# MoE expert weight streaming: separate SBUF regions, semaphores and prefetch points for gate-up and down weights, with matching load and wait schedules on the sync and tensor engines

A Trainium2 kernel in raw Bass, reviewed for correctness before it was run.

## The reference

~~~python
import math
import jax, jax.numpy as jnp
from jax import lax
import numpy as np
D_MODEL = 1024
BATCH = 1
SEQ = 128
DEPTH = 2
DEC_BATCH = 1
DEC_SEQ = 256
PAST_LEN = 128
GRID_W = 64
Q_BLOCK = 128
RET_CHUNK = 128
ROPE_BASE = 10000.0
EPS = 1e-6
MLA_HEADS = 8
MLA_NOPE = 64
MLA_ROPE = 32
MLA_V = 64
MLA_Q_LORA = 384
MLA_KV_LORA = 256
GQA_HEADS = 8
GQA_KV_HEADS = 2
GQA_HD = 64
RET_HEADS = 4
RET_DK = 64
RET_DV = 128
DIFF_HEADS = 4
DIFF_D = 64
DIFF_DV = 128
N_BRANCH = 4
BRANCH_W = 512
N_EXPERTS = 32
TOP_K = 4
N_GROUPS = 4
TOPK_GROUPS = 2
EXPERT_FF = 256
SHARED_FF = 256
ROUTE_SCALE = 2.5
IN_COLS = (MLA_Q_LORA + MLA_KV_LORA + MLA_ROPE
           + (GQA_HEADS + 2 * GQA_KV_HEADS) * GQA_HD
           + RET_HEADS * (2 * RET_DK + 2 * RET_DV)
           + DIFF_HEADS * (4 * DIFF_D + DIFF_DV)
           + N_BRANCH * D_MODEL)
kernel_name = "hybrid_diffusion_prefix_trunk_step"
def rms_norm(x, g):
    xf = x.astype(jnp.float32)
    y = xf * lax.rsqrt(jnp.mean(xf * xf, axis=-1, keepdims=True) + EPS)
    return (y * g.astype(jnp.float32)).astype(x.dtype)
def head_group_norm(o, g):
    mu = jnp.mean(o, axis=-1, keepdims=True)
    oc = o - mu
    y = oc * lax.rsqrt(jnp.mean(oc * oc, axis=-1, keepdims=True) + EPS)
    B, T = o.shape[:2]
    return y.reshape(B, T, -1) * g.astype(jnp.float32)
def _rope_1d(x, pos):
    half = x.shape[-1] // 2
    freq = ROPE_BASE ** (-jnp.arange(half, dtype=jnp.float32) / half)
    ang = pos.astype(jnp.float32)[:, None] * freq[None, :]
    shape = (1, pos.shape[0]) + (1,) * (x.ndim - 3) + (half,)
    cos = jnp.cos(ang).reshape(shape)
    sin = jnp.sin(ang).reshape(shape)
    xf = x.astype(jnp.float32)
    x1, x2 = xf[..., :half], xf[..., half:]
    return jnp.concatenate([x1 * cos - x2 * sin, x2 * cos + x1 * sin], axis=-1).astype(x.dtype)
def axial_rope(x, row, col):
    r = x.shape[-1] // 2
    return jnp.concatenate([_rope_1d(x[..., :r], row), _rope_1d(x[..., r:], col)], axis=-1)
def _attend_block(q, k, v, scale):
    s = jnp.einsum('bqkrd,bskd->bkrqs', q, k).astype(jnp.float32) * scale
    p = jax.nn.softmax(s, axis=-1).astype(v.dtype)
    return jnp.einsum('bkrqs,bske->bqkre', p, v)
def attend(q, k, v, scale):
    B, T = q.shape[:2]
    nb = T // Q_BLOCK
    qb = jnp.moveaxis(q.reshape((B, nb, Q_BLOCK) + q.shape[2:]), 1, 0)
    ob = lax.map(lambda qi: _attend_block(qi, k, v, scale), qb)
    return jnp.moveaxis(ob, 0, 1).reshape((B, T) + ob.shape[3:])
def retention_scan(q, k, v, log_gamma, s0):
    B, T, H, dk = q.shape
    dv = v.shape[-1]
    C = RET_CHUNK
    n = T // C
    f32 = jnp.float32
    idx = jnp.arange(C, dtype=f32)
    lg = log_gamma.astype(f32)[:, None]
    dist = idx[:, None] - idx[None, :]
    dmask = jnp.where(dist[None] >= 0, jnp.exp(lg[..., None] * jnp.maximum(dist, 0.0)[None]), 0.0)
    q_dec = jnp.exp(lg * (idx + 1.0)).T[None, :, :, None]
    k_dec = jnp.exp(lg * (C - 1.0 - idx)).T[None, :, :, None]
    chunk_dec = jnp.exp(lg[:, 0] * C)[None, :, None, None]
    qc = jnp.swapaxes(q.astype(f32).reshape(B, n, C, H, dk), 0, 1)
    kc = jnp.swapaxes(k.astype(f32).reshape(B, n, C, H, dk), 0, 1)
    vc = jnp.swapaxes(v.astype(f32).reshape(B, n, C, H, dv), 0, 1)
    def step(S, xs):
        qi, ki, vi = xs
        inner = jnp.einsum('bhij,bjhe->bihe', jnp.einsum('bihd,bjhd->bhij', qi, ki) * dmask[None], vi)
        cross = jnp.einsum('bihd,bhde->bihe', qi, S) * q_dec
        S_new = S * chunk_dec + jnp.einsum('bjhd,bjhe->bhde', ki * k_dec, vi)
        return S_new, inner + cross
    S, out = lax.scan(step, s0.astype(f32), (qc, kc, vc))
    return jnp.swapaxes(out, 0, 1).reshape(B, T, H, dv), S
def _split_cols(z):
    sizes = (MLA_Q_LORA, MLA_KV_LORA, MLA_ROPE,
             GQA_HEADS * GQA_HD, GQA_KV_HEADS * GQA_HD, GQA_KV_HEADS * GQA_HD,
             RET_HEADS * RET_DK, RET_HEADS * RET_DK, RET_HEADS * RET_DV, RET_HEADS * RET_DV,
             DIFF_HEADS * 2 * DIFF_D, DIFF_HEADS * 2 * DIFF_D, DIFF_HEADS * DIFF_DV,
             N_BRANCH * D_MODEL)
    offs = []
    acc = 0
    for s in sizes[:-1]:
        acc += s
        offs.append(acc)
    return jnp.split(z, offs, axis=-1)
def token_mixers(h, lp, lam_init, ctx, row, col):
    B, T, _ = h.shape
    dt = h.dtype
    latent = ctx is not None
    (cq, ckv, kpe, gq, gk, gv, rq, rk, rv, rg, dq, dk, dv, gl) = _split_cols(h @ lp['w_in'])
    qm = (rms_norm(cq, lp['g_mla_q']) @ lp['w_mla_uq']).reshape(B, T, MLA_HEADS, MLA_NOPE + MLA_ROPE)
    q_nope, q_pe = qm[..., :MLA_NOPE], qm[..., MLA_NOPE:]
    ckv = rms_norm(ckv, lp['g_mla_kv'])
    if latent:
        q_pe = axial_rope(q_pe, row, col)
        kpe_lat = axial_rope(kpe[:, :, None, :], row, col)[:, :, 0]
        ckv_all = jnp.concatenate([ctx['mla_ckv'].astype(dt), ckv], axis=1)
        kpe_all = jnp.concatenate([ctx['mla_kpe'].astype(dt), kpe_lat], axis=1)
    else:
        ckv_all, kpe_all = ckv, kpe
    S = ckv_all.shape[1]
    kv = (ckv_all @ lp['w_mla_ukv']).reshape(B, S, MLA_HEADS, MLA_NOPE + MLA_V)
    k_m = jnp.concatenate([kv[..., :MLA_NOPE],
                           jnp.broadcast_to(kpe_all[:, :, None, :], (B, S, MLA_HEADS, MLA_ROPE))], axis=-1)
    q_m = jnp.concatenate([q_nope, q_pe], axis=-1)[:, :, :, None, :]
    o_mla = attend(q_m, k_m, kv[..., MLA_NOPE:], (MLA_NOPE + MLA_ROPE) ** -0.5).reshape(B, T, BRANCH_W)
    gq = rms_norm(gq.reshape(B, T, GQA_HEADS, GQA_HD), lp['g_gqa_q'])
    gk = rms_norm(gk.reshape(B, T, GQA_KV_HEADS, GQA_HD), lp['g_gqa_k'])
    gv = gv.reshape(B, T, GQA_KV_HEADS, GQA_HD)
    if latent:
        gq = axial_rope(gq, row, col)
        gk_all = jnp.concatenate([ctx['gqa_k'].astype(dt), axial_rope(gk, row, col)], axis=1)
        gv_all = jnp.concatenate([ctx['gqa_v'].astype(dt), gv], axis=1)
    else:
        gk_all, gv_all = gk, gv
    o_gqa = attend(gq.reshape(B, T, GQA_KV_HEADS, GQA_HEADS // GQA_KV_HEADS, GQA_HD),
                   gk_all, gv_all, GQA_HD ** -0.5).reshape(B, T, BRANCH_W)
    rq = rq.reshape(B, T, RET_HEADS, RET_DK)
    rk = rk.reshape(B, T, RET_HEADS, RET_DK) * (RET_DK ** -0.5)
    rv = rv.reshape(B, T, RET_HEADS, RET_DV)
    lg = jax.nn.log_sigmoid(lp['ret_decay'].astype(jnp.float32))
    if latent:
        s_f0, s_b0 = ctx['ret'][:, 0], ctx['ret'][:, 1]
    else:
        s_f0 = jnp.zeros((B, RET_HEADS, RET_DK, RET_DV), jnp.float32)
        s_b0 = s_f0
    o_f, s_f = retention_scan(rq, rk, rv, lg[0], s_f0)
    o_b, s_b = retention_scan(jnp.flip(rq, 1), jnp.flip(rk, 1), jnp.flip(rv, 1), lg[1], s_b0)
    o_r = (head_group_norm(o_f + jnp.flip(o_b, 1), lp['g_ret'])
           * jax.nn.silu(rg.astype(jnp.float32))).astype(dt)
    dq = dq.reshape(B, T, DIFF_HEADS, 2, DIFF_D)
    dk = dk.reshape(B, T, DIFF_HEADS, 2, DIFF_D)
    dv = dv.reshape(B, T, DIFF_HEADS, DIFF_DV)
    if latent:
        dq = axial_rope(dq, row, col)
        dk_all = jnp.concatenate([ctx['diff_k'].astype(dt), axial_rope(dk, row, col)], axis=1)
        dv_all = jnp.concatenate([ctx['diff_v'].astype(dt), dv], axis=1)
    else:
        dk_all, dv_all = dk, dv
    lam_p = lp['diff_lambda'].astype(jnp.float32)
    lam = jnp.exp(jnp.sum(lam_p[0] * lam_p[1])) - jnp.exp(jnp.sum(lam_p[2] * lam_p[3])) + lam_init
    sc = DIFF_D ** -0.5
    a1 = attend(dq[:, :, :, 0:1, :], dk_all[:, :, :, 0, :], dv_all, sc)
    a2 = attend(dq[:, :, :, 1:2, :], dk_all[:, :, :, 1, :], dv_all, sc)
    o_d = (a1.astype(jnp.float32) - lam * a2.astype(jnp.float32))[:, :, :, 0, :]
    o_d = (rms_norm(o_d, lp['g_diff']) * (1.0 - lam_init)).reshape(B, T, BRANCH_W).astype(dt)
    br = jnp.stack([o_mla, o_gqa, o_r, o_d], axis=2)
    gates = jax.nn.sigmoid(gl.reshape(B, T, N_BRANCH, D_MODEL))
    merged = jnp.sum(gates * jnp.einsum('btnw,nwd->btnd', br, lp['w_br']), axis=2)
    out = merged @ lp['w_out']
    if latent:
        return out, None
    new_ret = jnp.stack([s_f, s_b], axis=1).astype(dt)
    return out, (ckv, kpe, gk, gv, dk, dv, new_ret)
def moe(h, lp):
    B, T, D = h.shape
    t = h.reshape(B * T, D)
    scores = jax.nn.sigmoid((t @ lp['w_router']).astype(jnp.float32))
    sel = scores + lp['b_router'].astype(jnp.float32)
    sel_g = sel.reshape(-1, N_GROUPS, N_EXPERTS // N_GROUPS)
    grp = jnp.sum(lax.top_k(sel_g, 2)[0], axis=-1)
    _, gidx = lax.top_k(grp, TOPK_GROUPS)
    gmask = jnp.any(gidx[:, :, None] == jnp.arange(N_GROUPS)[None, None, :], axis=1)
    masked = jnp.where(gmask[:, :, None], sel_g, -jnp.inf).reshape(-1, N_EXPERTS)
    _, eidx = lax.top_k(masked, TOP_K)
    w = jnp.take_along_axis(scores, eidx, axis=-1)
    w = w / jnp.sum(w, axis=-1, keepdims=True) * ROUTE_SCALE
    combine = jnp.sum(jax.nn.one_hot(eidx, N_EXPERTS, dtype=jnp.float32) * w[..., None], axis=1)
    gu = jnp.einsum('nd,edf->nef', t, lp['w_exp_gu'])
    a = jax.nn.silu(gu[..., :EXPERT_FF]) * gu[..., EXPERT_FF:]
    a = (a * combine[..., None].astype(a.dtype)).reshape(-1, N_EXPERTS * EXPERT_FF)
    routed = a @ lp['w_exp_down'].reshape(N_EXPERTS * EXPERT_FF, D_MODEL)
    sgu = t @ lp['w_sh_gu']
    shared = (jax.nn.silu(sgu[:, :SHARED_FF]) * sgu[:, SHARED_FF:]) @ lp['w_sh_down']
    return (routed + shared).reshape(B, T, D)
def trunk_layer(x, cvec, l, lp, ctx, row, col):
    mod = jax.nn.silu(cvec) @ lp['w_mod'] + lp['b_mod']
    sh1, sc1, g1, sh2, sc2, g2 = jnp.split(mod[:, None, :], 6, axis=-1)
    lam_init = 0.8 - 0.6 * math.exp(-0.3 * l)
    h = rms_norm(x, lp['g_pre1']) * (1.0 + sc1) + sh1
    m, new_cache = token_mixers(h, lp, lam_init, ctx, row, col)
    x = x + g1 * rms_norm(m, lp['g_post1'])
    h = rms_norm(x, lp['g_pre2']) * (1.0 + sc2) + sh2
    x = x + g2 * rms_norm(moe(h, lp), lp['g_post2'])
    return x, new_cache
def setup_inputs(seed: int = 0) -> dict:
    key = jax.random.key(seed)
    ks = iter(jax.random.split(key, 48))
    f32 = jnp.float32
    def nrm(shape, scale=1.0):
        return jax.random.normal(next(ks), shape, f32) * scale
    def gain(shape):
        return 1.0 + 0.02 * jax.random.normal(next(ks), shape, f32)
    L = DEPTH
    D = D_MODEL
    decay_base = jnp.log(2.0 ** (5.0 + jnp.arange(RET_HEADS, dtype=f32)) - 1.0)
    return {
        'x_prompt': nrm((BATCH, SEQ, D)),
        'x_sample': nrm((DEC_BATCH, DEC_SEQ, D)),
        'cache_mla_ckv': nrm((DEC_BATCH, L, PAST_LEN, MLA_KV_LORA)),
        'cache_mla_kpe': nrm((DEC_BATCH, L, PAST_LEN, MLA_ROPE)),
        'cache_gqa_k': nrm((DEC_BATCH, L, PAST_LEN, GQA_KV_HEADS, GQA_HD)),
        'cache_gqa_v': nrm((DEC_BATCH, L, PAST_LEN, GQA_KV_HEADS, GQA_HD)),
        'cache_diff_k': nrm((DEC_BATCH, L, PAST_LEN, DIFF_HEADS, 2, DIFF_D)),
        'cache_diff_v': nrm((DEC_BATCH, L, PAST_LEN, DIFF_HEADS, DIFF_DV)),
        'state_ret': nrm((DEC_BATCH, L, 2, RET_HEADS, RET_DK, RET_DV), 0.5),
        'c': nrm((DEC_BATCH, D)),
        'c_ctx': nrm((D,)),
        'w_mod': nrm((L, D, 6 * D), 0.5 * D ** -0.5),
        'b_mod': nrm((L, 6 * D), 0.02),
        'g_pre1': gain((L, D)),
        'g_post1': gain((L, D)),
        'g_pre2': gain((L, D)),
        'g_post2': gain((L, D)),
        'w_in': nrm((L, D, IN_COLS), D ** -0.5),
        'g_mla_q': gain((L, MLA_Q_LORA)),
        'w_mla_uq': nrm((L, MLA_Q_LORA, MLA_HEADS * (MLA_NOPE + MLA_ROPE)), MLA_Q_LORA ** -0.5),
        'g_mla_kv': gain((L, MLA_KV_LORA)),
        'w_mla_ukv': nrm((L, MLA_KV_LORA, MLA_HEADS * (MLA_NOPE + MLA_V)), MLA_KV_LORA ** -0.5),
        'g_gqa_q': gain((L, GQA_HD)),
        'g_gqa_k': gain((L, GQA_HD)),
        'ret_decay': decay_base + nrm((L, 2, RET_HEADS), 0.05),
        'g_ret': gain((L, RET_HEADS * RET_DV)),
        'diff_lambda': nrm((L, 4, DIFF_D), 0.1),
        'g_diff': gain((L, DIFF_DV)),
        'w_br': nrm((L, N_BRANCH, BRANCH_W, D), BRANCH_W ** -0.5),
        'w_out': nrm((L, D, D), D ** -0.5),
        'w_router': nrm((L, D, N_EXPERTS), D ** -0.5),
        'b_router': nrm((L, N_EXPERTS), 0.01),
        'w_exp_gu': nrm((L, N_EXPERTS, D, 2 * EXPERT_FF), D ** -0.5),
        'w_exp_down': nrm((L, N_EXPERTS, EXPERT_FF, D), EXPERT_FF ** -0.5),
        'w_sh_gu': nrm((L, D, 2 * SHARED_FF), D ** -0.5),
        'w_sh_down': nrm((L, SHARED_FF, D), SHARED_FF ** -0.5),
    }
def reference(x_prompt, x_sample, cache_mla_ckv, cache_mla_kpe, cache_gqa_k, cache_gqa_v,
              cache_diff_k, cache_diff_v, state_ret, c, c_ctx,
              w_mod, b_mod, g_pre1, g_post1, g_pre2, g_post2, w_in,
              g_mla_q, w_mla_uq, g_mla_kv, w_mla_ukv, g_gqa_q, g_gqa_k,
              ret_decay, g_ret, diff_lambda, g_diff, w_br, w_out,
              w_router, b_router, w_exp_gu, w_exp_down, w_sh_gu, w_sh_down):
    T_lat = x_sample.shape[1]
    rows = T_lat // GRID_W
    rr, cc = jnp.meshgrid(jnp.arange(rows), jnp.arange(GRID_W), indexing='ij')
    row, col = rr.reshape(-1), cc.reshape(-1)
    yp, ys = x_prompt, x_sample
    l_ckv, l_kpe, l_gk, l_gv, l_dk, l_dv, l_ret = [], [], [], [], [], [], []
    for l in range(DEPTH):
        lp = {
            'w_mod': w_mod[l], 'b_mod': b_mod[l],
            'g_pre1': g_pre1[l], 'g_post1': g_post1[l], 'g_pre2': g_pre2[l], 'g_post2': g_post2[l],
            'w_in': w_in[l],
            'g_mla_q': g_mla_q[l], 'w_mla_uq': w_mla_uq[l], 'g_mla_kv': g_mla_kv[l], 'w_mla_ukv': w_mla_ukv[l],
            'g_gqa_q': g_gqa_q[l], 'g_gqa_k': g_gqa_k[l],
            'ret_decay': ret_decay[l], 'g_ret': g_ret[l],
            'diff_lambda': diff_lambda[l], 'g_diff': g_diff[l],
            'w_br': w_br[l], 'w_out': w_out[l],
            'w_router': w_router[l], 'b_router': b_router[l],
            'w_exp_gu': w_exp_gu[l], 'w_exp_down': w_exp_down[l],
            'w_sh_gu': w_sh_gu[l], 'w_sh_down': w_sh_down[l],
        }
        yp, (n_ckv, n_kpe, n_gk, n_gv, n_dk, n_dv, n_ret) = trunk_layer(yp, c_ctx[None, :], l, lp, None, None, None)
        l_ckv.append(n_ckv); l_kpe.append(n_kpe); l_gk.append(n_gk); l_gv.append(n_gv)
        l_dk.append(n_dk); l_dv.append(n_dv); l_ret.append(n_ret)
        ctx = {
            'mla_ckv': cache_mla_ckv[:, l], 'mla_kpe': cache_mla_kpe[:, l],
            'gqa_k': cache_gqa_k[:, l], 'gqa_v': cache_gqa_v[:, l],
            'diff_k': cache_diff_k[:, l], 'diff_v': cache_diff_v[:, l],
            'ret': state_ret[:, l],
        }
        ys, _ = trunk_layer(ys, c, l, lp, ctx, row, col)
    new_mla_ckv = jnp.stack(l_ckv, axis=1)
    new_mla_kpe = jnp.stack(l_kpe, axis=1)
    new_gqa_k = jnp.stack(l_gk, axis=1)
    new_gqa_v = jnp.stack(l_gv, axis=1)
    new_diff_k = jnp.stack(l_dk, axis=1)
    new_diff_v = jnp.stack(l_dv, axis=1)
    new_state_ret = jnp.stack(l_ret, axis=1)
    return (yp, ys, new_mla_ckv, new_mla_kpe, new_gqa_k, new_gqa_v, new_diff_k, new_diff_v, new_state_ret)
_drawn_inputs = setup_inputs
def setup_inputs(seed=0):
    import zlib
    import numpy as np
    out = dict(_drawn_inputs(seed))
    spreads = {}
    factors = {'g_post2': 2.853, 'g_mla_q': 8.0, 'g_mla_kv': 2.842, 'g_gqa_q': 8.0}
    for name, (base, spread) in spreads.items():
        noise = np.random.default_rng([zlib.crc32(name.encode()), seed]).standard_normal(out[name].shape)
        drawn = base * np.exp(spread * noise) if base else spread * noise
        out[name] = __import__('jax').numpy.asarray(drawn.astype(out[name].dtype))
    for name, factor in factors.items():
        out[name] = (out[name] * factor).astype(out[name].dtype)
    return out
~~~

## The kernel before

This version passed the check below.

Parts that the change does not touch are left out, as marked.

~~~python
import math
from contextlib import ExitStack
import numpy as np
import concourse.bass as bass
from concourse import mybir
P = 128
D = 1024
KD = D // P
T = 3
DEPTH = 2
F32 = mybir.dt.float32
U32 = mybir.dt.uint32
ALU = mybir.AluOpType
ACT = mybir.ActivationFunctionType
AX = mybir.AxisListType.X
EPS = 1e-6
C = 512
Q_LORA, KV_LORA, M_ROPE, M_NOPE, M_V, M_HEADS = 384, 256, 32, 64, 64, 8
M_HD = M_NOPE + M_ROPE
HALF = M_HEADS // 2
HD, G_HEADS, G_KV = 64, 8, 2
R_HEADS, R_DK, R_DV = 4, 64, 128
F_HEADS, F_DV = 4, 128
NE, TOPK, NG, TOPG, FF = 32, 4, 4, 2, 256
EG = NE // NG
ROUTE_SCALE = 2.5
NBR = 4
BW = 512
SEG = {}
# ... lines 30 to 35 left out
ZC = _at
SEGS = list(SEG)
Z_CQ, Z_CKV, Z_KPE = 0, Q_LORA, Q_LORA + KV_LORA
Z_GQ, Z_GK = SEG["gq"][0], SEG["gkv"][0]
Z_GV = Z_GK + G_KV * HD
Z_RQ = SEG["rqk"][0]
Z_RK = Z_RQ + R_HEADS * R_DK
Z_RV, Z_RG = SEG["rv"][0], SEG["rg"][0]
Z_DQ, Z_DK, Z_DV = SEG["dq"][0], SEG["dk"][0], SEG["dv"][0]
OUT_COLS = [Z_CQ, Z_GQ, Z_RQ, Z_DQ]
Z_MERGED = Z_RV
Z_M = Z_DQ
GAIN = {}
# ... lines 49 to 52 left out
GAINS = _at
K_ID, K_DF, K_DB, K_MF, K_MB, K_C64 = 0, 128, 256, 384, 512, 640
K_S64, K_C32, K_S32, K_POS, K_IOTA, K_N = 768, 896, 960, 1024, 1028, 1060
RANK_COLS = NE * NE
# ... lines 57 to 109 left out
MAPS = attention_maps()
def plan_jobs():
# ... lines 112 to 191 left out
    jobs.add(("route",), "act")
    jobs.add(("gu", "s", 0), "dve")
    for t in range(T):
        if t == T - 1:
            jobs.add(("place",), "dve")
        if t + 1 < T:
            jobs.add(("gu", "s", t + 1), "dve")
        jobs.add(("aT", "s", t), "act")
        jobs.add(("y", "s", t, 0), "dve")
        jobs.add(("y", "s", t, 1), "dve")
    for i in range(2):
        for h in range(2):
            jobs.add(("xt", i, h), ("act", "dve")[h], BANK_XT + h)
    jobs.add(("gu", 0), "dve", BANK_GU)
    return jobs
CHOICES = T * P * TOPK
MORE = (CHOICES - 1) // (P + 1)
assert T == 3 and MORE == 11
NT = NE + MORE + 1
BANK_XT, BANK_GU, BANK_AT, BANK_Y = 0, 2, 4, 5
STEP = (("xt0", "act"), ("xt1", "dve"), ("gu", "dve"), ("aT", "act"), ("y0", "act"), ("y1", "dve"))
TURN_JOBS, TURN_TAKEN = 2 * len(STEP), 6
JOBS = plan_jobs()
FILLS = ([("mod", m) for m in range(12)] + [("z", s) for s in SEGS] + [("uq",), ("ukv",)]
         + [f for n in range(NBR) for c in range(2) for f in (("gl", n, c), ("br", n, c))] + [("out", 0), ("out", 1)])
SLOTS = 3
SLOT = KD * C
FILL = {key: i for i, key in enumerate(FILLS)}
def last_user(key):
    if key[0] == "mod":
        return key
    return {"uq": ("qm", 1, T - 1), "ukv": ("kv", 1, 3)}.get(key[0], (*key, T - 1))
MAX_AT = {}
for _g in ("ma", "mb", "g", "d"):
    for _m in MAPS[_g]:
        for _key in ((("S1", *_m), ("S2", *_m)) if _g == "d" else (_m,)):
            MAX_AT[_key] = len(MAX_AT) + 1
GATES = [(n, c, t) for n in range(NBR) for c in range(2) for t in range(T)]
N_PARAMS = 21
ESLOT = SLOTS * SLOT // 2
def trunk(nc, a):
    J = JOBS
    with ExitStack() as ctx:
        def sb(name, n, parts=P):
            return ctx.enter_context(nc.sbuf_tensor(name, [parts, n], F32))
        const = sb("const", K_N)
        x = sb("x", T * D)
        hT = sb("hT", KD * T * P)
        zf = sb("zf", 13824)
        W = sb("W", SLOTS * SLOT)
        silT = sb("silT", KD * 2)
        gains = sb("gains", GAINS)
        wr = sb("wr", KD * NE)
        brt = sb("brt", NE)
        gpre = sb("gpre", 2 * KD)
# ... lines 247 to 270 left out
        c_dv = sb("c_dv", F_HEADS * F_DV)
        state0 = sb("state0", R_HEADS * R_DV)
        kdup = sb("kdup", 4 * G_KV * 2 * HD)
        rtmp = sb("rtmp", (G_HEADS + G_KV) * HD)
        psum = ctx.enter_context(nc.psum_tensor("psum", [P, 8, C], F32))
        names = ["psum_filled", "act_emptied", "dve_emptied", "params_in", "bmod_in",
                 "x_squared", "var_ready", "head_rs", "earlier_in", "root_ready", "xn_ready", "modT_ready",
                 "gp_ready", "dve_link", "act_link", "pool_link", "cq_ready", "ckv_ready",
                 "gqa_ready", "kdup_ready", "diff_roped", "qm_roped", "km_ready", "max_ready",
                 "pd_ready", "lam_ready", "absx_ready", "expx_ready", "u_ready", "ln_ready", "lg_ready",
                 "dec_ready", "qkfb_ready", "masks_raw", "mask_ready", "state_ready", "state_out", "ro_ready",
                 "do_ready", "gate_ready", "merged_ready", "m_squared", "x_ready", "chosen_ready", "slots_ready", "ones_ready", "gathers", "sp_steps", "table_reset", "slots_out", "table_in", "rows_out", "tables_ready", "summed", "silu_ready",
                 "lam_dots", "lam_exps", "head_normed"]
        names += ["gates_out", "gates_in", "cache_out"] + [f"{n}{i}" for n in ("x_landed", "y_written", "index_copied") for i in range(2)]
        names += [f"y_landed{i}" for i in range(6)]
        landed_names = [f"w_landed{i}" for i in range(SLOTS)] + ["e_landed0", "e_landed1"]
        sems = [nc.alloc_semaphore(n) for n in names + landed_names]
        S = dict(zip(names + landed_names, sems))
        const_in = nc.alloc_semaphore("const_in")
        silc_in = nc.alloc_semaphore("silc_in")
        silc_ready = nc.alloc_semaphore("silc_ready")
        y_out = nc.alloc_semaphore("y_out")
        zeros_ready = nc.alloc_semaphore("zeros_ready")
        zeros_out = nc.alloc_semaphore("zeros_out")
        def cview(at, n):
            return const[:, at:at + n]
        ident = cview(K_ID, P)
        xv = x[:, :].rearrange("p (t n) -> p t n", t=T)
        hTv = hT[:, :].rearrange("p (k n) -> p k n", k=KD)
        z = zf[:, 0:T * ZC].rearrange("p (t n) -> p t n", t=T)
        modrow = zf[0:2, 0:6 * D]
# ... lines 302 to 323 left out
        AT = [r.rearrange("p (h n) -> p h n", h=R_HEADS) for r in (PTb[:, 0:512], Pb[:, 0:512], Pb[:, 512:1024])]
# ... lines 325 to 346 left out
        tokens = vm[:, 1068:1068 + NT].bitcast(U32)
        index = vm[:, 1120:1122].bitcast(U32)
        expert_f, expert_u = vm[:, 1124:1124 + NT], vm[:, 1172:1172 + NT].bitcast(U32)
        turns_f, turns_u = vm[:, 1220:1221], vm[:, 1221:1222].bitcast(U32)
        ones = vm[:, 1232:1360]
        iota = const[:, K_IOTA:K_IOTA + NE]
        earlier = vm[:, 0:RANK_COLS]
        before = earlier.rearrange("p (i j) -> p i j", i=NE)
        rt = Pb[:, :].rearrange("p (s t e) -> p s t e", s=12, t=T)
        R_EXP, R_SC, R_SEL, R_RANK, R_COMB, R_MSEL, R_TOP, R_GRP, R_POS, R_SLOT, R_TMP, R_ROW = range(12)
        def slot(i):
            return W[:, (i % SLOTS) * SLOT:(i % SLOTS + 1) * SLOT]
        def weights(key, k, n):
            return slot(FILL[key])[:, 0:k * n].rearrange("p (k n) -> p k n", k=k)
        def expert_gu(s):
            return W[:, s * ESLOT:s * ESLOT + SLOT].rearrange("p (k n) -> p k n", k=KD)
        def expert_dn(s):
            return W[:, s * ESLOT + SLOT:(s + 1) * ESLOT].rearrange("p (k n) -> p k n", k=2)
        def landed(key):
            i = FILL[key]
            return S[f"w_landed{i % SLOTS}"], 16 * (i // SLOTS + 1)
        def filled(key):
            return S["psum_filled"], J.filled(key)
        def emptied(key):
            return S["act_emptied" if J.taker[key] == "act" else "dve_emptied"], J.rank[key]
        def bank(key, n=C, parts=slice(0, P)):
            return psum[parts, J.bank(key), 0:n]
        def rows(ap, l):
            r = ap[bass.ds(l, 1)]
            n = len(ap.shape)
            if n == 2:
                return r.rearrange("o n -> (o n)")
            return r.rearrange("o a b -> (o a) b") if n == 3 else r.rearrange("o a b c -> (o a) b c")
        def spread(ap1):
            return ap1.partition_broadcast(P)
        def in_turn(turn, e, name):
# ... lines 383 to 386 left out
            return (len(J.number) + at + 1 + turn * TURN_JOBS,
                    S["act_emptied" if taker == "act" else "dve_emptied"], J.taken[taker] + rank + turn * TURN_TAKEN)
        def job_filled(turn, e, name, less=0):
            return S["psum_filled"], in_turn(turn, e, name)[0] - less
        def job_emptied(turn, e, name, less=0):
# ... lines 392 to 395 left out
        LESS = {"filled": (2, 5), "act": (1, 2), "dve": (1, 3)}
        def turns_of(eng):
            eng.wait_ge(S["tables_ready"], 1)
            return eng.value_load(turns_u[0:1, 0:1], min_val=NE // 2, max_val=NT // 2)
        def linker(eng, sem):
            n = [0]
# ... lines 402 to 438 left out
        def out_cols(g, h, t):
# ... lines 440 to 444 left out
            return z[:, t, Z_DQ + F_DV * h:Z_DQ + F_DV * (h + 1)]
        with nc.Block() as block:
            @block.sync
            def _(sp):
                sp.dma_start(const[:, :], a["consts"]).then_inc(const_in, 16)
                sp.dma_start(xv[:, 0, :], a["x_prompt"][0]).then_inc(const_in, 16)
                sp.dma_start(xv[:, 1:3, :], a["x_sample"][0].rearrange("(t p) n -> p t n", p=P)).then_inc(const_in, 16)
                sp.dma_start(silTv[:, :, 0], a["c_ctx"].rearrange("(k p) -> p k", p=P), allow_slow_non_contiguous=True).then_inc(silc_in, 16)
                sp.dma_start(silTv[:, :, 1], a["c"][0].rearrange("(k p) -> p k", p=P), allow_slow_non_contiguous=True).then_inc(silc_in, 16)
                sp.wait_ge(const_in, 48)
            @block.scalar
            def _(act):
# ... lines 457 to 465 left out
        with nc.Fori(0, DEPTH) as l:
            with nc.Block() as block:
                @block.sync
                def _(sp):
                    def source(key):
                        kind = key[0]
                        if kind == "mod":
                            return rows(a["w_mod"], l)[:, key[1] * C:(key[1] + 1) * C], KD, C
                        if kind == "z":
                            at, n = SEG[key[1]]
                            return rows(a["w_in"], l)[:, at:at + n], KD, n
                        if kind == "gl":
                            at = ZC + key[1] * D + key[2] * C
                            return rows(a["w_in"], l)[:, at:at + C], KD, C
                        if kind == "uq":
                            return rows(a["w_mla_uq"], l), 3, M_HEADS * M_HD
                        if kind == "ukv":
                            return rows(a["w_mla_ukv"], l), 2, D
                        if kind == "br":
                            return rows(a["w_br"], l)[key[1]][:, key[2] * C:(key[2] + 1) * C], 4, C
                        return rows(a["w_out"], l)[:, key[1] * C:(key[1] + 1) * C], KD, C
                    for i, key in enumerate(FILLS):
                        src, k, n = source(key)
                        if i >= SLOTS:
                            sp.wait_ge(*filled(last_user(FILLS[i - SLOTS])))
                        sp.dma_start(weights(key, k, n), src.rearrange("(k p) n -> p k n", p=P)).then_inc(landed(key)[0], 16)
                    def load_expert(s, gu, dn):
                        sp.dma_start(expert_gu(s), gu.rearrange("(k p) n -> p k n", p=P)).then_inc(S[f"e_landed{s}"], 16)
                        sp.dma_start(expert_dn(s), dn.rearrange("(k p) n -> p k n", p=P)).then_inc(S[f"e_landed{s}"], 16)
                    def expert(e):
                        gu = a["w_exp_gu"].rearrange("l e d n -> (l e) d n")[bass.ds(l * NE + e, 1)].rearrange("o d n -> (o d) n")
                        dn = a["w_exp_down"].rearrange("l e f d -> (l e) f d")[bass.ds(l * NE + e, 1)].rearrange("o f d -> (o f) d")
                        return gu, dn
                    sp.wait_ge(*filled(("out", 1, T - 1)))
                    load_expert(1, rows(a["w_sh_gu"], l), rows(a["w_sh_down"], l))
                    load_expert(0, *expert(0))
                    sp.wait_ge(*filled(("y", "s", T - 1, 1)))
                    load_expert(1, *expert(1))
                    for e in range(2):
                        sp.sem_inc(S[f"y_written{e}"], 16)
                    turns = turns_of(sp)
                    def write_rows(turn, e, less=(0, 0)):
                        sp.wait_ge(*job_emptied(turn, e, "y0", less[0]))
                        sp.sem_inc(S["sp_steps"], 1)
                        sp.wait_ge(*job_emptied(turn, e, "y1", less[1]))
                        sp.sem_inc(S["sp_steps"], 1)
                        dst = a["y_slots"].rearrange("(p i) n -> p i n", i=NT)[:, bass.ds(turn * 2 + e, 1), :].rearrange("p o n -> p (o n)")
                        sp.dma_start(dst, yrow[:, e, :]).then_inc(S[f"y_written{e}"], 16)
                    with sp.Fori(0, turns - 1) as turn:
                        for e in range(2):
                            sp.wait_ge(*job_filled(turn, e, "y1"))
                            sp.sem_inc(S["sp_steps"], 1)
                            which = sp.value_load(expert_u[0:1, bass.ds(turn * 2 + e + 2, 1)], min_val=0, max_val=NE - 1)
                            load_expert(e, *expert(which))
                            write_rows(turn, e)
                    for e in range(2):
                        write_rows(turns - 1, e, (LESS["act"][e], LESS["dve"][e]))
                @block.gpsimd
                def _(pool):
                    link = linker(pool, S["pool_link"])
                    out = a["outs"]
                    def row(name):
                        r = out[name][0][bass.ds(l, 1)]
                        return r.rearrange({3: "o s n -> (o s) n", 4: "o s k d -> (o s) (k d)",
                                            5: "o s h c d -> (o s) (h c d)"}[len(r.shape)])
                    pool.wait_ge(*emptied(("mod", 11)))
                    for n, at in enumerate((2 * D, 5 * D)):
                        pool.dma_start(a["gate_rows"][n], modrow[:, at:at + D]).then_inc(S["gates_out"], 16)
                    pool.wait_ge(*emptied(("z", "gkv", 0)))
                    pool.dma_start(row("mla_kpe"), z[:, 0, Z_KPE:Z_KPE + M_ROPE]).then_inc(S["cache_out"], 16)
                    pool.dma_start(row("gqa_v"), z[:, 0, Z_GV:Z_GV + P]).then_inc(S["cache_out"], 16)
# ... lines 537 to 551 left out
                    for kt in range(4):
                        src = tile_rows(c_gk, Z_GK, G_KV * HD, kt).rearrange("p (k d) -> p k d", d=HD)
                        if kt == 1:
                            pool.wait_ge(S["params_in"], 16 * N_PARAMS)
                        for c in range(2):
                            ins = nc.gpsimd.tensor_copy(kdv[:, kt, :, c, :], src)
                    ins.then_inc(S["kdup_ready"], 1)
                    for t in (1, 2):
# ... lines 560 to 566 left out
                    for r in range(2):
                        so = out["state_ret"][0][bass.ds(l, 1)].rearrange("o r h k v -> (o r) k h v")[r]
                        pool.dma_start(so, state_ctx[64 * r:64 * r + 64, :].rearrange("p (h v) -> p h v", h=R_HEADS)
                                       ).then_inc(S["cache_out"], 16)
                    def fetch_gates(n):
                        for v in range(2):
                            pool.dma_start(gp[:, v, :], spread(a["gate_rows"][n, v])).then_inc(S["gates_in"], 16)
                        pool.dma_start(gpost, spread(rows(a["g_post1" if n == 0 else "g_post2"], l))).then_inc(S["gates_in"], 16)
                    pool.wait_ge(*filled(("R", T - 1)))
                    nc.gpsimd.memset(ones, 1.0).then_inc(S["ones_ready"], 1)
                    pool.wait_ge(*filled(("mgT", 0)))
                    fetch_gates(0)
                    pool.wait_ge(*filled(("gu", "s", 0)))
                    fetch_gates(1)
                    pool.wait_ge(S["table_reset"], 16)
                    pool.wait_ge(S["slots_ready"], 1)
                    for i in range(T * TOPK):
                        pool.indirect_dma_start(a["slot_tokens"], bass.IndirectOffsetOnAxis(ap=slot_u[:, i:i + 1], axis=0),
                                                token_u[:, i // TOPK:i // TOPK + 1], None).then_inc(S["slots_out"], 16)
                    pool.wait_ge(S["slots_out"], 16 * T * TOPK)
                    pool.dma_start(tokens, a["slot_tokens"].rearrange("(p i) o -> p (i o)", i=NT)).then_inc(S["table_in"], 16)
                    pool.wait_ge(S["table_in"], 16)
                    pool.wait_ge(S["rows_out"], 16 * T)
                    def gather(tile, e, n):
                        col = tokens[:, tile:tile + 1] if isinstance(tile, int) else tokens[:, bass.ds(tile, 1)]
                        nc.gpsimd.tensor_copy(index[:, e:e + 1], col).then_inc(S[f"index_copied{e}"], 1)
                        pool.wait_ge(S[f"index_copied{e}"], n)
                        pool.sem_inc(S["gathers"], 1)
                        pool.indirect_dma_start(xg[:, e, :], None, a["token_rows"],
                                                bass.IndirectOffsetOnAxis(ap=index[:, e:e + 1], axis=0)).then_inc(S[f"x_landed{e}"], 16)
                    for e in range(2):
                        gather(e, e, 1)
# ... lines 599 to 602 left out
                    with pool.Fori(0, turns - 2) as turn:
                        for e in range(2):
                            pool.wait_ge(*job_filled(turn, e, "xt1"))
                            gather(turn * 2 + e + 4, e, turn + 3)
                    for e in range(2):
                        pool.wait_ge(S[f"y_written{e}"], turns * 16 + 16)
                        pool.sem_inc(S["gathers"], 1)
                    for i in range(T * TOPK):
                        if i >= 6:
                            pool.wait_ge(S["summed"], i - 5)
                        pool.indirect_dma_start(ybuf[:, i % 6, :], None, a["y_slots"],
                                                bass.IndirectOffsetOnAxis(ap=slot_u[:, i:i + 1], axis=0)).then_inc(S[f"y_landed{i % 6}"], 16)
                    pool.wait_ge(S["cache_out"], 16 * 8)
                    pool.wait_ge(S["summed"], T * TOPK)
                @block.scalar
                def _(act):
                    link = linker(act, S["act_link"])
                    def dma(dst, src, sem="params_in", scattered=False):
                        act.dma_start(dst, src, allow_slow_non_contiguous=scattered).then_inc(S[sem], 16)
                    dma(modrow, rows(a["b_mod"], l).partition_broadcast(2), "bmod_in")
                    for n, name in enumerate(("g_pre1", "g_pre2")):
# ... lines 624 to 804 left out
                    for t in range(T + 1):
                        if t < T:
                            act.wait_ge(*filled(("gu", "s", t)))
                            nc.scalar.activation(silu[:, t % 2, :], bank(("gu", "s", t), FF), ACT.Silu).then_inc(S["silu_ready"], 1)
                        if t:
                            act.wait_ge(*filled(("aT", "s", t - 1)))
                            nc.scalar.activation(aT[:, (t - 1) % 2].rearrange("p f n -> p (f n)"), bank(("aT", "s", t - 1), FF),
                                                 ACT.Copy).then_inc(S["act_emptied"], 1)
                    for i in range(2):
                        act.wait_ge(*filled(("xt", i, 0)))
                        nc.scalar.activation(xT[:, i, 0:4].rearrange("p k n -> p (k n)"), psum[:, BANK_XT, :], ACT.Copy).then_inc(S["act_emptied"], 1)
                    act.wait_ge(*filled(("gu", 0)))
                    nc.scalar.activation(silu[:, 0, :], psum[:, BANK_GU, 0:FF], ACT.Silu).then_inc(S["silu_ready"], 1)
                    turns = turns_of(act)
                    def steps(turn, last=False):
                        for e in range(2):
                            less = LESS["filled"][e] if last else 0
                            if not last:
                                act.wait_ge(*job_filled(turn, e, "xt0"))
                                nc.scalar.activation(xT[:, e, 0:4].rearrange("p k n -> p (k n)"), psum[:, BANK_XT, :],
                                                     ACT.Copy).then_inc(S["act_emptied"], 1)
                            if not (last and e == 1):
                                act.wait_ge(*job_filled(turn, e, "gu", 2 if last else 0))
                                nc.scalar.activation(silu[:, 1 - e, :], psum[:, BANK_GU + 1 - e, 0:FF], ACT.Silu).then_inc(S["silu_ready"], 1)
                            act.wait_ge(*job_filled(turn, e, "aT", less))
                            nc.scalar.activation(aT[:, e].rearrange("p f n -> p (f n)"), psum[:, BANK_AT, 0:FF],
                                                 ACT.Copy).then_inc(S["act_emptied"], 1)
                            act.wait_ge(*job_filled(turn, e, "y0", less))
                            act.wait_ge(S[f"y_written{e}"], turn * 16 + 16)
                            nc.scalar.activation(yrow[:, e, 0:C], psum[:, BANK_Y, :], ACT.Copy).then_inc(S["act_emptied"], 1)
# ... lines 835 to 841 left out
                def _(dve):
                    V = nc.vector
# ... lines 844 to 848 left out
                    def one_over_root(n, site):
                        dve.wait_ge(S["root_ready"], site + 1)
                        link(V.reciprocal(rs[:, 0:n], rs[:, 0:n]))
                    def empty(key, dst, src):
                        dve.wait_ge(*filled(key))
                        V.tensor_copy(dst, src).then_inc(S["dve_emptied"], 1)
                    dve.wait_ge(S["x_squared"], T)
                    variance(0, T, D, 0)
# ... lines 857 to 927 left out
                    def largest(key):
# ... lines 929 to 932 left out
                        V.tensor_reduce(nmax[:, col:col + 1], bank(key, P * len(keys_of(t))), AX, ALU.max,
                                        negate=True).then_inc(S["max_ready"], 1)
                    def softmax_maps(g):
                        m = MAPS[g]
# ... lines 937 to 1117 left out
                    link(V.scalar_tensor_tensor(rt[:, R_COMB], rt[:, R_COMB], ROUTE_SCALE,
                                                mu[:, 0:3, None].to_broadcast([P, T, NE]), ALU.mult, ALU.mult))
                    def product(gu, s, n):
                        dve.wait_ge(S["silu_ready"], n)
                        V.tensor_tensor(av[:, s], psum[:, gu, FF:2 * FF], silu[:, s], ALU.mult).then_inc(S["dve_emptied"], 1)
                    product(J.bank(("gu", "s", 0)), 0, 1)
                    product(J.bank(("gu", "s", 1)), 1, 2)
# ... lines 1125 to 1181 left out
                    turns = turns_of(dve)
                    def steps(turn, last=False):
                        for e in range(2):
                            less = LESS["filled"][e] if last else 0
                            if not last:
                                dve.wait_ge(*job_filled(turn, e, "xt1"))
                                V.tensor_copy(xT[:, e, 4:8].rearrange("p k n -> p (k n)"), psum[:, BANK_XT + 1, :]).then_inc(S["dve_emptied"], 1)
                            if not (last and e == 1):
                                product(BANK_GU + 1 - e, 1 - e, turn * 2 + e + T + 2)
                            dve.wait_ge(*job_filled(turn, e, "y1", less))
                            dve.wait_ge(S[f"y_written{e}"], turn * 16 + 16)
                            V.tensor_copy(yrow[:, e, C:], psum[:, BANK_Y + 1, :]).then_inc(S["dve_emptied"], 1)
# ... lines 1194 to 1203 left out
                def _(pe):
# ... lines 1205 to 1211 left out
                    def turn_rows(key, sources, n=P):
# ... lines 1213 to 1215 left out
                        ins.then_inc(S["psum_filled"], 1)
                    def project(key, t, w, at, n, k_tiles, src=hTv):
                        bank_free(key)
                        multiply(key, bank(key, n), [(src[:, k, t * P:(t + 1) * P], w[:, k, at:at + n])
# ... lines 1220 to 1364 left out
                    for n in range(NBR):
# ... lines 1366 to 1368 left out
                        for c in range(2):
                            pe.wait_ge(*landed(("gl", n, c)))
                            pe.wait_ge(*landed(("br", n, c)))
                            for t in range(T):
                                project(("gl", n, c, t), t, weights(("gl", n, c), KD, C), 0, C, KD)
                                if c == 0 and t == 0:
                                    pe.wait_ge(*emptied(("oT", n, 3)))
                                project(("br", n, c, t), t, weights(("br", n, c), 4, C), 0, C, 4, oT)
# ... lines 1377 to 1393 left out
                    for t in range(T):
                        ins = multiply(("route",), psum[:, J.bank(("route",)), t * NE:(t + 1) * NE],
                                       [(hTv[:, k, t * P:(t + 1) * P], wr[:, k * NE:(k + 1) * NE]) for k in range(KD)])
                    ins.then_inc(S["psum_filled"], 1)
                    def turn_product(dst, s):
                        for f in range(2):
                            ins = nc.tensor.transpose(psum[:, dst, f * P:(f + 1) * P], av[:, s, f * P:(f + 1) * P], ident)
                        ins.then_inc(S["psum_filled"], 1)
                    def down(dst, s, w, c):
                        multiply(None, psum[:, dst, :], [(aT[:, s, f, :], expert_dn(w)[:, f, c * C:(c + 1) * C]) for f in range(2)]
                                 ).then_inc(S["psum_filled"], 1)
                    def shared_gate_up(t):
                        bank_free(("gu", "s", t))
                        multiply(None, bank(("gu", "s", t)), [(hTv[:, k, t * P:(t + 1) * P], expert_gu(1)[:, k, :]) for k in range(KD)]
                                 ).then_inc(S["psum_filled"], 1)
                    pe.wait_ge(S["e_landed1"], 32)
                    shared_gate_up(0)
                    for t in range(T):
                        if t == T - 1:
                            pe.wait_ge(S["chosen_ready"], 1)
                            pe.wait_ge(S["ones_ready"], 1)
                            bank_free(("place",))
                            chosen = rt[:, R_TOP]
                            for q in range(T + 1):
                                pairs = [(ones, chosen[:, b, :]) for b in range(min(q, T))]
                                if q < T:
                                    pairs.append((cview(K_MF, P), chosen[:, q, :]))
                                ins = multiply(None, psum[:, J.bank(("place",)), q * NE:(q + 1) * NE], pairs)
                            ins.then_inc(S["psum_filled"], 1)
                        if t + 1 < T:
                            shared_gate_up(t + 1)
                        pe.wait_ge(*emptied(("gu", "s", t)))
                        bank_free(("aT", "s", t))
                        turn_product(J.bank(("aT", "s", t)), t % 2)
# ... lines 1428 to 1431 left out
                    def turn_gathered(s):
                        for h in range(2):
                            for k in range(4):
                                ins = nc.tensor.transpose(psum[:, BANK_XT + h, k * P:(k + 1) * P], xg[:, s, (4 * h + k) * P:(4 * h + k + 1) * P], ident)
                            ins.then_inc(S["psum_filled"], 1)
                    def gate_up(s):
                        multiply(None, psum[:, BANK_GU + s, :], [(xT[:, s, k, :], expert_gu(s)[:, k, :]) for k in range(KD)]
                                 ).then_inc(S["psum_filled"], 1)
                    for i in range(2):
                        pe.wait_ge(S[f"x_landed{i}"], 16)
                        for h in range(2):
                            bank_free(("xt", i, h))
                        turn_gathered(i)
                    pe.wait_ge(*emptied(("xt", 0, 0)))
                    pe.wait_ge(*emptied(("xt", 0, 1)))
                    pe.wait_ge(S["e_landed0"], 32)
                    bank_free(("gu", 0))
                    gate_up(0)
                    pe.wait_ge(S["act_emptied"], J.taken["act"])
                    pe.wait_ge(S["dve_emptied"], J.taken["dve"])
                    turns = turns_of(pe)
                    def steps(turn, last=False):
                        for e in range(2):
                            less = {"act": LESS["act"][e], "dve": LESS["dve"][e]} if last else {"act": 0, "dve": 0}
                            before = previous(turn, e)
                            gone = (1 if last and e == 1 else 0)
                            if not last:
                                pe.wait_ge(S[f"x_landed{e}"], turn * 16 + 32)
                                pe.wait_ge(*job_emptied(*before, "xt0"))
                                pe.wait_ge(*job_emptied(*before, "xt1"))
                                turn_gathered(e)
                            if not (last and e == 1):
                                if last:
                                    pe.wait_ge(*job_emptied(*before, "xt0"))
                                    pe.wait_ge(*job_emptied(*before, "xt1"))
                                pe.wait_ge(S[f"e_landed{1 - e}"], turn * 32 + 64)
                                gate_up(1 - e)
                            pe.wait_ge(*job_emptied(*before, "gu", gone))
                            pe.wait_ge(*job_emptied(*before, "aT", gone))
                            turn_product(BANK_AT, e)
                            pe.wait_ge(*job_emptied(turn, e, "aT", less["act"]))
                            pe.wait_ge(*job_emptied(*before, "y0", gone))
                            down(BANK_Y, e, e, 0)
                            pe.wait_ge(*job_emptied(*before, "y1", gone))
                            down(BANK_Y + 1, e, e, 1)
                    with pe.Fori(0, turns - 1) as turn:
                        steps(turn)
                    steps(turns - 1, last=True)
            nc.gpsimd.dma_reset(range(sems[0].num, sems[-1].num + 1))
            nc.gpsimd.sem_clear(range(sems[0].num, sems[-1].num + 1))
            nc.all_engine_barrier()
        with nc.Block() as block:
            @block.sync
            def _(sp):
                sp.dma_start(a["outs"]["y_prompt"][0], xv[:, 0, :]).then_inc(y_out, 16)
                sp.dma_start(a["outs"]["y_sample"][0].rearrange("(t p) n -> p t n", p=P), xv[:, 1:3, :]).then_inc(y_out, 16)
                sp.wait_ge(y_out, 32)
INPUTS = ["x_prompt", "x_sample", "cache_mla_ckv", "cache_mla_kpe", "cache_gqa_k", "cache_gqa_v", "cache_diff_k",
          "cache_diff_v", "state_ret", "c", "c_ctx", "w_mod", "b_mod", "g_pre1", "g_post1", "g_pre2", "g_post2", "w_in",
          "g_mla_q", "w_mla_uq", "g_mla_kv", "w_mla_ukv", "g_gqa_q", "g_gqa_k", "ret_decay", "g_ret", "diff_lambda",
          "g_diff", "w_br", "w_out", "w_router", "b_router", "w_exp_gu", "w_exp_down", "w_sh_gu", "w_sh_down"]
OUTPUTS = [("y_prompt", (1, P, D)), ("y_sample", (1, 2 * P, D)), ("mla_ckv", (1, DEPTH, P, KV_LORA)),
           ("mla_kpe", (1, DEPTH, P, M_ROPE)), ("gqa_k", (1, DEPTH, P, G_KV, HD)), ("gqa_v", (1, DEPTH, P, G_KV, HD)),
           ("diff_k", (1, DEPTH, P, F_HEADS, 2, HD)), ("diff_v", (1, DEPTH, P, F_HEADS, F_DV)),
           ("state_ret", (1, DEPTH, 2, R_HEADS, R_DK, R_DV))]
def kernel(**inputs):
    import concourse.bacc as bacc
    from concourse.bass_utils import run_bass_kernel_spmd
    nc = bacc.Bacc("TRN2", target_bir_lowering=False, num_devices=1)
    consts, earlier, lam_init = constants()
    no_tokens = np.ascontiguousarray(np.broadcast_to(np.arange(P, dtype=np.uint32)[:, None], (P, NT)))
    arrays = {name: np.ascontiguousarray(inputs[name]) for name in INPUTS}
    arrays.update(consts=consts, earlier=earlier, lam_init=lam_init, no_tokens=no_tokens)
    a = {name: nc.dram_tensor(f"in_{name}", v.shape, U32 if name == "no_tokens" else F32, kind="ExternalInput").ap() for name, v in arrays.items()}
    a["gate_rows"] = nc.dram_tensor("gate_rows", (2, 2, D), F32, kind="Internal").ap()
    a["token_rows"] = nc.dram_tensor("token_rows", (T * P, D), F32, kind="Internal").ap()
    a["y_slots"] = nc.dram_tensor("y_slots", (P * NT, D), F32, kind="Internal").ap()
    a["slot_tokens"] = nc.dram_tensor("slot_tokens", (P * NT, 1), U32, kind="Internal").ap()
    a["outs"] = {name: nc.dram_tensor(f"out_{name}", shape, F32, kind="ExternalOutput").ap() for name, shape in OUTPUTS}
# ... lines 1511 to 1514 left out
~~~

## The change

Each expert's gate-up and down weights used to be loaded together and replaced only after the down product of that slot. The change gives the two matrices their own double buffers in `W` and their own landed semaphores. Gate-up weights for tile n+3 can then be fetched as soon as the gate-up product of tile n+1 is done, while down weights are still replaced after the down product. The load loop on the sync engine is shortened by one turn, and a peeled last turn skips the load that no tile needs.

~~~diff
--- before.py
+++ after.py
@@ -227,9 +227,8 @@
         for _key in ((("S1", *_m), ("S2", *_m)) if _g == "d" else (_m,)):
             MAX_AT[_key] = len(MAX_AT) + 1
 GATES = [(n, c, t) for n in range(NBR) for c in range(2) for t in range(T)]
 N_PARAMS = 21
-ESLOT = SLOTS * SLOT // 2
 def trunk(nc, a):
     J = JOBS
     with ExitStack() as ctx:
         def sb(name, n, parts=P):
@@ -282,9 +281,9 @@
                  "do_ready", "gate_ready", "merged_ready", "m_squared", "x_ready", "chosen_ready", "slots_ready", "ones_ready", "gathers", "sp_steps", "table_reset", "slots_out", "table_in", "rows_out", "tables_ready", "summed", "silu_ready",
                  "lam_dots", "lam_exps", "head_normed"]
         names += ["gates_out", "gates_in", "cache_out"] + [f"{n}{i}" for n in ("x_landed", "y_written", "index_copied") for i in range(2)]
         names += [f"y_landed{i}" for i in range(6)]
-        landed_names = [f"w_landed{i}" for i in range(SLOTS)] + ["e_landed0", "e_landed1"]
+        landed_names = [f"w_landed{i}" for i in range(SLOTS)] + ["gu_landed0", "gu_landed1", "dn_landed0", "dn_landed1"]
         sems = [nc.alloc_semaphore(n) for n in names + landed_names]
         S = dict(zip(names + landed_names, sems))
         const_in = nc.alloc_semaphore("const_in")
         silc_in = nc.alloc_semaphore("silc_in")
@@ -358,11 +357,11 @@
             return W[:, (i % SLOTS) * SLOT:(i % SLOTS + 1) * SLOT]
         def weights(key, k, n):
             return slot(FILL[key])[:, 0:k * n].rearrange("p (k n) -> p k n", k=k)
         def expert_gu(s):
-            return W[:, s * ESLOT:s * ESLOT + SLOT].rearrange("p (k n) -> p k n", k=KD)
+            return W[:, s * SLOT:(s + 1) * SLOT].rearrange("p (k n) -> p k n", k=KD)
         def expert_dn(s):
-            return W[:, s * ESLOT + SLOT:(s + 1) * ESLOT].rearrange("p (k n) -> p k n", k=2)
+            return W[:, 2 * SLOT + s * SLOT // 2:2 * SLOT + (s + 1) * SLOT // 2].rearrange("p (k n) -> p k n", k=2)
         def landed(key):
             i = FILL[key]
             return S[f"w_landed{i % SLOTS}"], 16 * (i // SLOTS + 1)
         def filled(key):
@@ -488,20 +487,25 @@
                         src, k, n = source(key)
                         if i >= SLOTS:
                             sp.wait_ge(*filled(last_user(FILLS[i - SLOTS])))
                         sp.dma_start(weights(key, k, n), src.rearrange("(k p) n -> p k n", p=P)).then_inc(landed(key)[0], 16)
-                    def load_expert(s, gu, dn):
-                        sp.dma_start(expert_gu(s), gu.rearrange("(k p) n -> p k n", p=P)).then_inc(S[f"e_landed{s}"], 16)
-                        sp.dma_start(expert_dn(s), dn.rearrange("(k p) n -> p k n", p=P)).then_inc(S[f"e_landed{s}"], 16)
-                    def expert(e):
-                        gu = a["w_exp_gu"].rearrange("l e d n -> (l e) d n")[bass.ds(l * NE + e, 1)].rearrange("o d n -> (o d) n")
-                        dn = a["w_exp_down"].rearrange("l e f d -> (l e) f d")[bass.ds(l * NE + e, 1)].rearrange("o f d -> (o f) d")
-                        return gu, dn
+                    def load_gate_up(s, src):
+                        sp.dma_start(expert_gu(s), src.rearrange("(k p) n -> p k n", p=P)).then_inc(S[f"gu_landed{s}"], 16)
+                    def load_down(s, src):
+                        sp.dma_start(expert_dn(s), src.rearrange("(k p) n -> p k n", p=P)).then_inc(S[f"dn_landed{s}"], 16)
+                    def expert(name, e):
+                        return a[name].rearrange("l e d n -> (l e) d n")[bass.ds(l * NE + e, 1)].rearrange("o d n -> (o d) n")
                     sp.wait_ge(*filled(("out", 1, T - 1)))
-                    load_expert(1, rows(a["w_sh_gu"], l), rows(a["w_sh_down"], l))
-                    load_expert(0, *expert(0))
+                    load_gate_up(1, rows(a["w_sh_gu"], l))
+                    load_down(1, rows(a["w_sh_down"], l))
+                    load_gate_up(0, expert("w_exp_gu", 0))
+                    load_down(0, expert("w_exp_down", 0))
+                    sp.wait_ge(*filled(("gu", "s", T - 1)))
+                    load_gate_up(1, expert("w_exp_gu", 1))
                     sp.wait_ge(*filled(("y", "s", T - 1, 1)))
-                    load_expert(1, *expert(1))
+                    load_down(1, expert("w_exp_down", 1))
+                    sp.wait_ge(*filled(("gu", 0)))
+                    load_gate_up(0, expert("w_exp_gu", 2))
                     for e in range(2):
                         sp.sem_inc(S[f"y_written{e}"], 16)
                     turns = turns_of(sp)
                     def write_rows(turn, e, less=(0, 0)):
@@ -510,15 +514,23 @@
                         sp.wait_ge(*job_emptied(turn, e, "y1", less[1]))
                         sp.sem_inc(S["sp_steps"], 1)
                         dst = a["y_slots"].rearrange("(p i) n -> p i n", i=NT)[:, bass.ds(turn * 2 + e, 1), :].rearrange("p o n -> p (o n)")
                         sp.dma_start(dst, yrow[:, e, :]).then_inc(S[f"y_written{e}"], 16)
-                    with sp.Fori(0, turns - 1) as turn:
+                    def expert_of(tile):
+                        sp.sem_inc(S["sp_steps"], 1)
+                        return sp.value_load(expert_u[0:1, bass.ds(tile, 1)], min_val=0, max_val=NE - 1)
+                    def steps(turn, last=False):
                         for e in range(2):
+                            tile = turn * 2 + e
+                            if not (last and e == 1):
+                                sp.wait_ge(*job_filled(turn, e, "gu"))
+                                load_gate_up(1 - e, expert("w_exp_gu", expert_of(tile + 3)))
                             sp.wait_ge(*job_filled(turn, e, "y1"))
-                            sp.sem_inc(S["sp_steps"], 1)
-                            which = sp.value_load(expert_u[0:1, bass.ds(turn * 2 + e + 2, 1)], min_val=0, max_val=NE - 1)
-                            load_expert(e, *expert(which))
+                            load_down(e, expert("w_exp_down", expert_of(tile + 2)))
                             write_rows(turn, e)
+                    with sp.Fori(0, turns - 2) as turn:
+                        steps(turn)
+                    steps(turns - 2, last=True)
                     for e in range(2):
                         write_rows(turns - 1, e, (LESS["act"][e], LESS["dve"][e]))
                 @block.gpsimd
                 def _(pool):
@@ -1405,10 +1417,11 @@
                     def shared_gate_up(t):
                         bank_free(("gu", "s", t))
                         multiply(None, bank(("gu", "s", t)), [(hTv[:, k, t * P:(t + 1) * P], expert_gu(1)[:, k, :]) for k in range(KD)]
                                  ).then_inc(S["psum_filled"], 1)
-                    pe.wait_ge(S["e_landed1"], 32)
+                    pe.wait_ge(S["gu_landed1"], 16)
                     shared_gate_up(0)
+                    pe.wait_ge(S["dn_landed1"], 16)
                     for t in range(T):
                         if t == T - 1:
                             pe.wait_ge(S["chosen_ready"], 1)
                             pe.wait_ge(S["ones_ready"], 1)
@@ -1443,9 +1456,9 @@
                             bank_free(("xt", i, h))
                         turn_gathered(i)
                     pe.wait_ge(*emptied(("xt", 0, 0)))
                     pe.wait_ge(*emptied(("xt", 0, 1)))
-                    pe.wait_ge(S["e_landed0"], 32)
+                    pe.wait_ge(S["gu_landed0"], 16)
                     bank_free(("gu", 0))
                     gate_up(0)
                     pe.wait_ge(S["act_emptied"], J.taken["act"])
                     pe.wait_ge(S["dve_emptied"], J.taken["dve"])
@@ -1463,14 +1476,15 @@
                             if not (last and e == 1):
                                 if last:
                                     pe.wait_ge(*job_emptied(*before, "xt0"))
                                     pe.wait_ge(*job_emptied(*before, "xt1"))
-                                pe.wait_ge(S[f"e_landed{1 - e}"], turn * 32 + 64)
+                                pe.wait_ge(S[f"gu_landed{1 - e}"], turn * 16 + 32)
                                 gate_up(1 - e)
                             pe.wait_ge(*job_emptied(*before, "gu", gone))
                             pe.wait_ge(*job_emptied(*before, "aT", gone))
                             turn_product(BANK_AT, e)
                             pe.wait_ge(*job_emptied(turn, e, "aT", less["act"]))
+                            pe.wait_ge(S[f"dn_landed{e}"], turn * 16 + 16 * (e + 1))
                             pe.wait_ge(*job_emptied(*before, "y0", gone))
                             down(BANK_Y, e, e, 0)
                             pe.wait_ge(*job_emptied(*before, "y1", gone))
                             down(BANK_Y + 1, e, e, 1)
~~~

## The check

The check is the build for the chip, then a run in the instruction-level simulator with its race detector on. The run must end, and the outputs must be finite and agree with the reference within bounds. The ways it can end:

A. it passes
B. a data race: two accesses to the same memory (SBUF, PSUM or DRAM) that nothing orders, a PSUM bank conflict among them
C. a semaphore race: a wait that different increments can meet, or an increment or clear that is not ordered with a wait and can change what the wait sees
D. deadlock or hang: instructions wait on each other for ever, whether the build finds the cycle, the simulator stops, or the run times out
E. NaN or inf turns up in an output or on the way
F. wrong values: finite, but they differ from the reference by more than the check allows
G. a read of memory that was never written or still holds another tile's data, or an access out of bounds
H. the build refuses the kernel: no space, an operand or instruction that the hardware rules do not allow, or a check of the builder such as low-precision accumulation
I. the chip stops the program with an error

## The review, before the run

**Layout.** `SLOT` is 8·512 = 4096 and `W` has 12288 columns. Gate-up 0 is 0:4096 and gate-up 1 is 4096:8192. Down 0 is 8192:10240 and down 1 is 10240:12288. These are disjoint and in bounds. The `k=KD` and `k=2` views still give 512 and 1024 columns. The rearrange shared by both expert tensors gives (1024, 512) and (256, 1024).

**First writes into `W`.** All four regions are written only after `filled(("out", 1, T - 1))`, the last user of the projection weights. This is the same guard as before.

**Gate-up reuse.** Region 1 holds the shared weights. It is overwritten with expert 1 after `filled(("gu", "s", T - 1))`, the last shared gate-up. Region 0 takes expert 2 after `filled(("gu", 0))`. In the loop, `load_gate_up(1 - e, ...)` follows `job_filled(turn, e, "gu")`, which is exactly the product that read region 1-e.

**Gate-up counts.**
- `gu_landed1` receives shared, tile 1, tile 3 and so on, so tile 2t+1 brings it to 16(t+2).
- `gu_landed0` receives tiles 0, 2, 4 and so on, so tile 2t+2 brings it to 16(t+2).
- PE waits for `turn * 16 + 32` in both halves, which matches.
- Tile parity matches: 2t+e+3 has parity 1-e, the region written.

**Down counts.** Tile 2t brings `dn_landed0` to 16(t+1). Tile 2t+1 brings `dn_landed1` to 16(t+2), because the shared load came first. The wait `turn * 16 + 16 * (e + 1)` gives both values. Region e is reloaded after `job_filled(turn, e, "y1")`, the last reader.

**Two DMAs on one semaphore.** The Trainium skill (DMA: Bandwidth & Descriptors) warns that a later transfer's partial increments can satisfy an earlier wait. Here every later load on a semaphore is issued after a PE job that itself waited for the earlier load. No two loads are in flight on one semaphore.

**Loop ends.**
- `sp.Fori(0, turns - 2)` ends at turn turns-3, which loads gate-up up to tile 2·turns-2.
- The peeled turn loads gate-up 2·turns-1 and down 2·turns-2 and 2·turns-1, and skips tile 2·turns.
- PE's last waits are 16·turns on `gu_landed0`, 16(turns+1) on `gu_landed1`, and 16·turns and 16(turns+1) on the down pair. All are met exactly.
- PE runs turn turns-2 as a full turn, so no `LESS` correction is due in the peeled turn.
- `y_written` gets 16 + 16·turns, which the pool's final wait expects.

**Indices.** With turns at most 22, the largest `expert_u` column is 43 of 44. The loop body reaches only 42.

**Deadlock.** The sync engine now waits for `("gu", 0)` before it seeds `y_written`. That semaphore is first needed in turn 0, and nothing before `("gu", 0)` needs a later sync instruction. Within a step the sync engine waits for gu, then y1, then the emptied rows, in PE's own order. Each load needed in turn t is issued in turn t-1 or in the prelude.

**Ordering the old joint wait might have hidden.**
- Bank `BANK_GU + 1 - e` is free because the previous step waited for its product before `turn_product`.
- `xT` is guarded by the `xt0` and `xt1` emptied waits.
- `silu`, `av` and `aT` follow from PE order and the emptied counts. None relied on the down weights having landed.

**Semaphores.** Two more are allocated inside the contiguous range that is reset after each layer. The wait, `sem_inc`, `value_load`, DMA sequence is kept for every load whose expert is read from `expert_u`.

**Least trusted place.** `expert("w_exp_gu", 2)` is fixed before the tables are read. It must agree with the tile 2 entry that later feeds `expert_of` for the down weights. Experts 0 and 1 were already fixed in the same way, and `NT = NE + MORE + 1` with at least `NE // 2` turns points to one fixed first tile per expert and overflow tiles after them. The table code itself is not shown. Even if tiles ran consecutively, a mismatch would need expert 0 or 1 to take more than 128 of 1536 choices, against a mean of 48. Extra register use on the sync engine is a smaller doubt.

Chances: A 89%, B 2%, C 2%, D 2%, E 0.5%, F 2%, G 0.5%, H 1.5%, I 0.5%.

Forecast: A.

## The result

The version passed the check.

## Why

The run ended with correct values and no race reported. No version with a part left out is shown, so the account below comes from reading the code.

**Regions of `W`.** With `SLOT` = 4096, gate-up takes 0:4096 and 4096:8192. `expert_dn` takes 8192:10240 and 10240:12288, and 12288 is the width of `W`. Keeping the old `s * ESLOT` offsets for one pair would have put an early gate-up load over down weights still being read.

**Overwriting gate-up.** In each step, `load_gate_up(1 - e, ...)` follows `sp.wait_ge(*job_filled(turn, e, "gu"))`. That job is `gate_up(1 - e)`, the last reader of the region. In the prelude, `filled(("gu", "s", T - 1))` does the same for region 1 and `filled(("gu", 0))` for region 0. Writing region `e` at this point would have replaced weights of the other parity.

**Overwriting down.** `load_down(e, ...)` still follows `job_filled(turn, e, "y1")`. Moving it up beside the gate-up load would have raced with `down(BANK_Y, e, e, 0)` and `down(BANK_Y + 1, e, e, 1)`.

**Landed counts.**
- Gate-up of tile 2t+1 brings `gu_landed1` to 16(t+2), because the shared load came first.
- Gate-up of tile 2t+2 brings `gu_landed0` to 16(t+2), because tile 0 came first.
- `turn * 16 + 32` therefore fits both halves of a step.
- Down of tile 2t brings `dn_landed0` to 16(t+1). Down of tile 2t+1 brings `dn_landed1` to 16(t+2).
- `turn * 16 + 16 * (e + 1)` gives these two values.

With a plain `turn * 16 + 16`, the wait in turn 0 for `e == 1` would already be met by the shared down load. In a later turn the tensor engine could then have read down region 1 while the down weights of tile 2t+1 were landing.

**One load in flight per semaphore.** The Trainium skill, in "DMA: Bandwidth & Descriptors", says that a second transfer on the same semaphore can fill the count of an unfinished first. The change uses four semaphores. Each new load on one of them follows a tensor-engine job that had waited for the previous load. A shared `e_landed` would have mixed gate-up and down completions issued at different times.

**Loop end.** The sync loop runs turns 0 to turns-3, and `steps(turns - 2, last=True)` follows. Gate-up loads end at tile 2·turns-1, which brings both gate-up semaphores to their last waits. Without `if not (last and e == 1)`, `tile + 3` would be 2·turns. With the allowed maximum of 22 turns, that is column 44 of a view whose last column is 43. The extra load would also have no waiter before `dma_reset`.

The tensor engine runs turn turns-2 inside its own `Fori(0, turns - 1)`. Plain `job_filled` is therefore right in the peeled turn, and on the sync engine `LESS` belongs only to `write_rows(turns - 1, ...)`.

**No cycle.** In the tensor engine's program, the last shared gate-up, the last shared down and `gate_up(0)` come in that order. The sync prelude waits for them in the same order, and none of the three needs a later load. In each step both engines go through `gu` and then `y1`.

**What the evidence leaves open.** The code that fills `expert_u` and `turns_u` is not printed. That tile 2 always belongs to expert 2, as `expert("w_exp_gu", 2)` assumes, is not shown; the correct values support it for the inputs run alone. The number of turns in the run is not known, nor whether the earlier prefetch saves time.

## On a chip

The pass says nothing of speed on a chip, nor of routings that give another number of turns; not run. The ordering of each expert load before its reader rests on waits for full multiples of 16 with one load in flight per semaphore, which is the discipline the skill page "DMA: Bandwidth & Descriptors" asks for on trn2. No chip run of this kernel is shown.

## The review in hindsight

The forecast was right. The deciding step was to write the landed counts by tile parity, shared load included, and compare them with both wait formulas. The second was to pair each early load with the job that last read its region: "which is exactly the product that read region 1-e".

The loop end was also counted in full, down to the skipped tile 2·turns and the `expert_u` column limit of 43.

The place named as least trusted, the fixed load of expert 2, was a fair choice. It is the one new constant that must agree with table code not printed, and the review said so. Its fallback argument, 128 choices against a mean of 48, makes a mismatch look unlikely on drawn inputs and does not prove the assignment. The run agrees with it but does not settle it for all inputs.

## What to carry to other kernels

When one combined load is split in two with different prefetch distances, give each buffer of each half its own region and its own semaphore. Recount every wait from the first load, because an extra prelude load on one parity shifts that count by 16. For each load moved earlier, name the last job that reads the old bytes and check that the wait before the load names that job. At the end of the loop, check that the longer prefetch neither indexes past the table nor leaves a load that nobody waits for.
